# A change to a kernel

A Trainium2 kernel in Tile. Each change is traced through the code before it is run; then its result is given, and at the end why.

## The inputs

From the reference program:

~~~python
D_MODEL = 1024
BATCH = 1
SEQ = 256
DEPTH = 1
D_PLE = 256
RWKV_WIDTH = D_MODEL // 2
RWKV_HEAD = 64
RWKV_HEADS = RWKV_WIDTH // RWKV_HEAD
DECAY_LORA = 64
AAA_LORA = 64
GATE_LORA = 128
GN_EPS = RWKV_HEAD * 1e-5
DIFF_WIDTH = D_MODEL // 2
DIFF_HEADS = 4
DIFF_HEAD_DIM = DIFF_WIDTH // DIFF_HEADS // 2
SUBLN_EPS = 1e-5
Q_BLOCK = 128
D_FF = 4 * D_MODEL
NORM_EPS = 1e-6
RWKV_COLS = 3 * RWKV_WIDTH + DECAY_LORA + AAA_LORA + GATE_LORA
ATTN_COLS = 3 * DIFF_WIDTH
GATE_COLS = 2 * D_MODEL
IN_COLS = RWKV_COLS + ATTN_COLS + GATE_COLS
DEPTH_2 = 2
HEAD_DIM = 64
N_HEADS = D_MODEL // HEAD_DIM
D_MIX = N_HEADS * HEAD_DIM
H_A = N_HEADS // 2
H_B = N_HEADS - H_A
H_C = N_HEADS // 2
H_D = N_HEADS - H_C
D_FF_2 = 256 * ((8 * D_MODEL + 3 * 256 - 1) // (3 * 256))
FFN_RES_WEIGHT = 0.5
MOBA_BLOCK = 256
MOBA_TOPK = 3
MOBA_Q_BLOCK = 64
DILATED_BRANCHES = ((128, 1), (512, 4), (2048, 16))
ROPE_THETA = 10000.0
RMS_EPS = 1e-6
N_EVEN = (DEPTH_2 + 1) // 2
def setup_inputs(seed=0):
    out = dict(first_inputs(seed))
    for name, value in second_inputs(seed + 1).items():
        if name != "x":
            out[name + "_2"] = value
    return out
def setup_inputs(seed=0):
    import zlib
    import numpy as np
    out = dict(_drawn_inputs(seed))
    spreads = {}
    factors = {'rwkv_w2': 8.0,
     'rwkv_a0': 3.825,
     'rwkv_a2': 4.428,
     'rwkv_k_k': 7.146,
     'rwkv_k_a': 3.362,
     'rwkv_lnx_w': 3.559,
     'rwkv_lnx_b': 8.0,
     'lam_k1': 2.771,
     'lam_k2': 4.343,
     'norm_ple_g': 8.0,
     'norm_ffn1_2': 4.858,
     'norm_mix_2': 3.583,
     'g_q_b_2': 8.0,
     'g_k_b_2': 8.0,
     'b_f_2': 3.969,
     'g_q_c_2': 8.0,
     'g_k_c_2': 22.07,
     'g_q_d_2': 24.315,
     'g_k_d_2': 23.197,
     'norm_ffn2_2': 5.701}
    for name, (base, spread) in spreads.items():
        noise = np.random.default_rng([zlib.crc32(name.encode()), seed]).standard_normal(out[name].shape)
        drawn = base * np.exp(spread * noise) if base else spread * noise
        out[name] = jnp.asarray(drawn.astype(out[name].dtype))
    for name, factor in factors.items():
        out[name] = (out[name] * factor).astype(out[name].dtype)
    return out
~~~

## The kernel

This version passes the check below. Parts that the changes do not touch are left out, as marked.

~~~python
from contextlib import ExitStack
import concourse.bass as bass
import concourse.tile as tile
from concourse import mybir
from concourse._compat import with_exitstack
F32 = mybir.dt.float32
F32R = mybir.dt.float32r
BF16 = mybir.dt.bfloat16
I32 = mybir.dt.int32
U8 = mybir.dt.uint8
AF = mybir.ActivationFunctionType
ALU = mybir.AluOpType
AX = mybir.AxisListType
PSUM = bass.MemoryType.PSUM
SEQ = 256
D = 1024
DFF2 = 2816
FF_CHUNKS = [512, 512, 512, 256, 512, 512]
NEG = -1.0e30
KAPPA = 0.6065306597126334
LAMBDA_INIT = 0.8 - 0.6 * 1.0
_C = {}
# ... lines 23 to 31 left out
NCONST = _o
# ... lines 33 to 35 left out
    def put(name, a):
        o, w = _C[name]
        c[:, o:o + w] = a
# ... lines 39 to 65 left out
    cs = np.cos(ang.astype(np.float64)).astype(np.float32)
# ... lines 67 to 72 left out
HOLD_UNITS = 6
class Mark:
    def __init__(self):
        self.done, self.at, self.res = False, 0.0, None
class Side(Mark):
    def __init__(self, gen):
        Mark.__init__(self)
        self.gen, self.due, self.wait = gen, 0.0, ()
class Weave:
    def __init__(self):
        self.t, self.sides = 0.0, []
        self.credit, self.share, self.most = 0.0, 1.2, 1.0
    def earn(self, us):
        self.credit = min(self.most, self.credit + us * self.share)
    def due(self, s):
        at = s.due
        for m in s.wait:
            if not m.done:
                return 1e30
            at = max(at, m.at)
        return at
# ... lines 94 to 104 left out
        s.wait, s.due = (), self.t
# ... lines 106 to 109 left out
    def finish(self, m, lat):
        m.done, m.at = True, self.t + lat
    def spawn(self, gen):
        s = Side(gen)
        self.step(s)
        if not s.done:
            self.sides.append(s)
        return s
    def pump(self, free=False):
        while free or self.credit > 0:
            s = min(self.sides, key=self.due, default=None)
            if s is None or self.due(s) > self.t:
                return
            self.step(s)
    def until(self, cond):
        if not cond():
            self.pump(True)
        while not cond():
            self.t = max(self.t, min(self.due(s) for s in self.sides))
            assert self.t < 1e29, "a stream waits for itself"
            self.pump(True)
    def need(self, m):
        self.until(lambda: m.done)
        self.t = max(self.t, m.at)
        return m.res
class Slots:
    def __init__(self, W, pool, tag, shape, n):
        self.W, self.pool, self.tag, self.shape = W, pool, tag, shape
        self.free = [(0.0, i) for i in range(n)]
    def pop(self):
        at, i = min(self.free)
        self.free.remove((at, i))
        self.W.t = max(self.W.t, at)
        return i, self.pool.tile(self.shape, F32, name=self.tag, tag=f"{self.tag}{i}", bufs=1)
    def put(self, i, lat):
        self.free.append((self.W.t + lat, i))
    def get(self, keep=lambda: 0):
        while len(self.free) <= keep() or min(self.free)[0] > self.W.t:
            yield 0.2
        return self.pop()
    def take(self):
        self.W.until(lambda: self.free)
        return self.pop()
class Ker:
    def __init__(self, ctx, tc, d):
# ... lines 155 to 158 left out
        self.const = ctx.enter_context(tc.tile_pool(name="const", bufs=1))
        self.xp = ctx.enter_context(tc.tile_pool(name="xp", bufs=1))
        self.act = ctx.enter_context(tc.tile_pool(name="act", bufs=2))
        self.ps = ctx.enter_context(tc.tile_pool(name="ps", bufs=1, space=PSUM))
        self.banks = Slots(self.W, self.ps, "b", [128, 512], 8)
        self.quota, self.held = 2, 0
        self.x = [self.xp.tile([128, D], F32, name=f"x{t}") for t in range(2)]
        self.pre = None
        self.holds = []
    def make_ident(self):
        nc = self.nc
        self.ident = self.const.tile([128, 128], F32, name="ident")
        nc.sync.dma_start(out=self.ident, in_=self.cst("ident"))
        self.identb = self.const.tile([128, 128], BF16, name="identb")
        nc.vector.tensor_copy(out=self.identb, in_=self.ident)
    def bank(self):
        i, t = self.banks.take()
        self.held += 1
        return i, t
    def drop(self, b, lat=1.0):
        self.held -= 1
        self.banks.put(b[0], lat)
    def sbank(self):
        return (yield from self.banks.get(lambda: max(0, self.quota - self.held)))
    def sdrop(self, b, lat=1.0):
        self.banks.put(b[0], lat)
    def mm(self, out, lhsT, rhs, start, stop, skip=False):
        n, m = 1, 1
        for s in rhs.shape[1:]:
            n *= s
        for s in lhsT.shape[1:]:
            m *= s
        if rhs.dtype == F32:
            ns = 53 if lhsT.shape[0] <= 32 else 2 * max(n, m) / 1.2
        else:
            ns = max(n / 2.4, m / 1.2)
        self.W.t += ns * 1e-3
        self.nc.tensor.matmul(out=out, lhsT=lhsT, rhs=rhs, start=start, stop=stop, skip_group_check=skip)
    def tr(self, out, src):
        self.W.t += 0.109
        self.nc.tensor.transpose(out=out, in_=src, identity=self.ident)
    def mm3(self, out, lhs, rhs, first, last):
        t = self.W.t
        self.mm(out, lhs[0], rhs[0], first, False)
        self.mm(out, lhs[0], rhs[1], False, False)
        self.mm(out, lhs[1], rhs[0], False, last)
        self.W.earn(self.W.t - t)
        self.W.pump()
    def cst(self, name, a=0, w=None):
        o, n = _C[name]
        w = n if w is None else w
        return self.d["consts"][:, o + a:o + a + w]
    def ctile(self, pool, name):
        t = pool.tile([128, _C[name][1]], F32, name=f"c_{name}", tag=f"c_{name}", bufs=1)
        self.nc.sync.dma_start(out=t, in_=self.cst(name))
        return t
    def bf_const(self, pool, name, stage="stage"):
        n = _C[name][1]
        b = pool.tile([128, n], BF16, name=f"cb_{name}", tag=f"cb_{name}", bufs=1)
        for a in range(0, n, 256):
            w = min(256, n - a)
            t = pool.tile([128, 256], F32, name="stage", tag=stage, bufs=2)
            self.nc.sync.dma_start(out=t[:, :w], in_=self.cst(name, a, w))
            self.nc.vector.tensor_copy(out=b[:, a:a + w], in_=t[:, :w])
        return b
    def bcast_row(self, pool, name, n, tag):
        t = pool.tile([128, n], F32, name=f"row_{tag}", tag=tag, bufs=1)
        self.nc.sync.dma_start(out=t, in_=self.d[name].to_broadcast([128, n]))
        return t
    def open_weights(self, ctx, src, index, raw_bufs, hl_bufs):
        self.unit = unit = UNIT
        self.wsrc, self.index = src, index
        self.rawp = ctx.enter_context(self.tc.tile_pool(name=f"raw{unit}", bufs=raw_bufs))
        self.hls = [(ctx.enter_context(self.tc.tile_pool(name=f"hl{unit}", bufs=hl_bufs)), hl_bufs)]
        self.turn = 0
    def more_weights(self, ctx, bufs):
        self.hls.append((ctx.enter_context(self.tc.tile_pool(name="hlx", bufs=bufs)), bufs))
    def wunit(self, src):
        nc = self.nc
        n = src.shape[1]
        raw = self.rawp.tile([128, self.unit], F32, tag="raw", name="raw")
# ... lines 240 to 246 left out
        hi = pool.tile([128, self.unit], F32R, tag="hi", name="hi")
        lo = pool.tile([128, self.unit], F32R, tag="lo", name="lo")
        self.split(hi[:, :n], lo[:, :n], raw[:, :n], True)
        return hi, lo
    def wblock(self, key):
        u0, kt, n = self.index[key]
        per = min(kt, self.unit // n)
        out = []
        for k0 in range(0, kt, per):
            k1 = min(kt, k0 + per)
            hi, lo = self.wunit(self.wsrc[u0 + k0 // per, :, :(k1 - k0) * n])
            out += [(hi[:, i * n:(i + 1) * n], lo[:, i * n:(i + 1) * n]) for i in range(k1 - k0)]
        return out
    def split(self, hi, lo, src, weights=False):
        self.nc.scalar.activation(out=hi, in_=src, func=AF.Copy)
        i = self.nc.vector.tensor_tensor(out=lo, in0=src, in1=hi.bitcast(F32), op=ALU.subtract)
        if weights:
            for h in self.holds:
                h[1] -= 1
                if -HOLD_UNITS <= h[1] < 0:
                    self.tc.add_manual_dep(i.ins, h[0], mybir.DependencyInfo(mybir.DependencyClass.NoSync, mybir.DependencyReason.DATA), reason="behind a norm")
    def hold(self, inst, skip):
        self.holds = [h for h in self.holds if h[1] >= -HOLD_UNITS] + [[inst.ins.name, skip]]
    def pin_exp_ln(self):
        self.pre = self.tc.keep_in_program_order(self.nc.scalar.preload_act_table_set("natural_log_exp_and_others")).ins
    def act_pinned(self, **kw):
        with self.tc.issue_after(self.pre):
            self.nc.scalar.activation(**kw)
    def rsqrt(self, pool, m, n, tag):
        nc = self.nc
        i = pool.tile([128, n], I32, name=f"rsi_{tag}", tag=f"rsi_{tag}")
        mh = pool.tile([128, n], F32, name=f"rsh_{tag}", tag=f"rsh_{tag}")
        a = pool.tile([128, n], F32, name=f"rsa_{tag}", tag=f"rsa_{tag}")
# ... lines 280 to 291 left out
    def mean_sq(self, x, tag, junk=None):
        if junk is None:
            junk = self.act.tile([128, D], F32, name="h", tag="h", bufs=4)
        ss = self.act.tile([128, 2], F32, name="ss", tag=f"ss{tag}")
        for s in range(2):
            c = slice(s * 512, s * 512 + 512)
            self.nc.scalar.activation(out=junk[:, c], in_=x[:, c], func=AF.Square, scale=D ** -0.5, accum_out=ss[:, s:s + 1])
        return ss, junk
    def rstd(self, ss, tag):
        m = self.act.tile([128, 1], F32, name="ms", tag=f"ms{tag}")
        self.nc.vector.tensor_scalar(out=m, in0=ss[:, 0:1], scalar1=ss[:, 1:2], scalar2=1e-6, op0=ALU.add, op1=ALU.add)
        return self.rsqrt(self.act, m, 1, tag)
    def norm(self, t, g, dst=None, lat=6.0, skip=None):
        if dst is None:
            dst = [self.act.tile([128, 8, 128], F32R, name=n, tag=n) for n in ("hTh", "hTl")]
        ss, h = self.mean_sq(self.x[t], "x")
        r = self.rstd(ss, "x")
        s = self.W.spawn(self.norm_rest(self.x[t], r, g, h, dst, lat, skip))
        s.res = dst
        return s
    def norm_rest(self, x, r, g, h, dst, lat, skip=None):
        for s in range(2):
            c = slice(s * 512, s * 512 + 512)
            i = self.nc.vector.scalar_tensor_tensor(out=h[:, c], in0=x[:, c], scalar=r, in1=g[:, c], op0=ALU.mult, op1=ALU.mult)
        if skip is not None:
            self.hold(i, skip)
        for s in range(2):
            yield lat if s == 0 else 0.3
            yield from self.flip4(h[:, s * 512:s * 512 + 512], dst[0][:, s * 4:s * 4 + 4], dst[1][:, s * 4:s * 4 + 4])
        return 1.6
    def flip4(self, src, hi, lo):
        n = src.shape[1] // 128
        b = yield from self.sbank()
        p = b[1]
        for i in range(n):
            self.tr(p[:, i * 128:(i + 1) * 128], src[:, i * 128:(i + 1) * 128])
        self.split(hi, lo, p[:, :n * 128].rearrange("p (a b) -> p a b", b=128))
        self.sdrop(b, 1.6)
    def flip_side(self, src, hi, lo, lat, wait=()):
        def gen():
            if wait:
                yield wait
            yield lat
            yield from self.flip4(src, hi, lo)
            return 1.6
        s = self.W.spawn(gen())
        s.res = (hi, lo)
        return s
    def mlp(self, pool, hT, names, i, chunks, kind, res, after):
# ... lines 341 to 345 left out
        for ci, w in enumerate(chunks):
# ... lines 347 to 350 left out
            for t, j in order:
# ... lines 352 to 356 left out
                if j == 0:
                    a[t] = pool.tile([128, 512], F32, tag="a", name="a", bufs=4)[:, :w]
                    nc.scalar.activation(out=a[t], in_=p, func=AF.Silu if kind == "swiglu" else AF.Relu)
                if j == nw - 1:
                    nc.vector.tensor_tensor(out=a[t], in0=a[t], in1=p, op=ALU.mult)
                    th = pool.tile([128, 4, 128], F32R, tag="aTh", name="aTh", bufs=5)
                    tl = pool.tile([128, 4, 128], F32R, tag="aTl", name="aTl", bufs=5)
# ... lines 364 to 391 left out
    def attn_consts(self, pool, layer):
        nc = self.nc
        A = self.A = {"causal": self.bf_const(pool, "causal")}
# ... lines 395 to 406 left out
        for g, pair in gains.items():
            if pair not in made:
                r = pool.tile([128, 2, 64], F32, name="grow", tag=f"grow{len(made)}", bufs=1)
# ... lines 410 to 414 left out
        if layer == 1:
            self.fbias = pool.tile([128, 8], F32, name="fbias", tag="fbias", bufs=1)
# ... lines 417 to 419 left out
        for t in range(2):
            st = pool.tile([128, 256], F32, name="stage", tag="stage", bufs=2)
# ... lines 422 to 424 left out
            gc = pool.tile([128, 2, 64], F32, name="gc", tag=f"gc{t}", bufs=1)
            gs = pool.tile([128, 2, 64], F32, name="gs", tag=f"gs{t}", bufs=1)
# ... lines 427 to 431 left out
    def qk_norm(self, pool, p, t, rope, gain, out):
        nc = self.nc
        sq = pool.tile([128, 512], F32, name="sq", tag="sq", bufs=2)
        nc.scalar.activation(out=sq, in_=p, func=AF.Square, scale=0.125)
        ss = pool.tile([128, 8], F32, name="qss", tag="qss")
# ... lines 437 to 439 left out
        qn = pool.tile([128, 512], F32, name="qn", tag="qn", bufs=2)
        v8 = lambda x: x.rearrange("p (h d) -> p h d", d=64)
        nc.vector.tensor_tensor(out=v8(qn), in0=v8(p), in1=r.unsqueeze(2).to_broadcast([128, 8, 64]), op=ALU.mult)
        for i in range(2):
# ... lines 444 to 449 left out
            b = pool.tile([128, 4, 64], F32, name="rb", tag="rb")
# ... lines 451 to 455 left out
    def forget_sums(self, pool, ps):
        nc = self.nc
        lf = []
        for t in range(2):
            x = pool.tile([128, 8], F32, name="fx", tag="fx")
            nc.vector.tensor_tensor(out=x, in0=ps(t), in1=self.fbias, op=ALU.add)
            e = pool.tile([128, 8], F32, name="fe", tag="fe")
            nc.scalar.activation(out=e, in_=x, func=AF.Abs)
            self.act_pinned(out=e, in_=e, func=AF.Exp, scale=-1.0)
            self.act_pinned(out=e, in_=e, func=AF.Ln, bias=1.0)
            l = pool.tile([128, 8], F32, name="lf", tag="lf")
            nc.vector.scalar_tensor_tensor(out=l, in0=x, scalar=0.0, in1=e, op0=ALU.min, op1=ALU.subtract)
            lf.append(l)
        yield 5.0
        b = yield from self.sbank()
        for t in range(2):
            p = b[1][:, t * 8:t * 8 + 8]
            if t:
                self.mm(p, self.A["ones"], lf[0], True, False)
            self.mm(p, self.A["tril"], lf[t], t == 0, True)
            c = pool.tile([128, 8], F32, name="cf", tag=f"cf{t}", bufs=1)
            n = pool.tile([128, 8], F32, name="ncf", tag=f"ncf{t}", bufs=1)
# ... lines 478 to 480 left out
        self.sdrop(b)
    def qk_side(self, pool, kind, g, t, b, qkT):
        nc = self.nc
        p = b[1]
        tok = slice(t * 128, t * 128 + 128)
        i, qk = yield from self.w2.get()
        if kind == "stick":
# ... lines 488 to 491 left out
        elif kind == "forget":
            qa = qk.rearrange("p (h d) -> p h d", d=66)
            self.qk_norm(pool, p, t, False, self.gain[g], qa[:, :, 0:64])
            self.sdrop(b, 5.5)
            one = self.A["ones"][:, 0:4]
# ... lines 497 to 503 left out
            for j in range(2):
                tb = yield from self.sbank()
                tr = tb[1][:66]
                for k in range(4):
# ... lines 508 to 523 left out
    def out_side(self, o, dst):
        b = yield from self.sbank()
        for k in range(2):
            self.tr(b[1][:, k * 128:(k + 1) * 128], o[:, k * 128:(k + 1) * 128])
        dst(b[1][:, :256].rearrange("p (a b) -> p a b", b=128))
        self.sdrop(b, 1.6)
    def softmax_side(self, pool, t, wait, lhs, rhs, vm, mask, cnt, dst):
# ... lines 531 to 533 left out
        l = pool.tile([128, 4], F32, name="l", tag="l", bufs=4)
        P, held = {}, []
        for par in range(2):
# ... lines 537 to 541 left out
            m = pool.tile([128, 2], F32, name="m", tag="m", bufs=4)
# ... lines 543 to 560 left out
        PT = {}
# ... lines 562 to 576 left out
        rl = pool.tile([128, 4], F32, name="rl", tag="rl", bufs=4)
# ... lines 578 to 582 left out
        av = ab[1][:, :256].rearrange("p (h d) -> p h d", d=64)
# ... lines 584 to 588 left out
        o = pool.tile([128, 256], F32, name="o", tag="o", bufs=3)
# ... lines 590 to 594 left out
    def stick_side(self, pool, h, ab, wait, kT, qT, vm):
        nc, mm = self.nc, self.mm
# ... lines 597 to 603 left out
        e = pool.tile([128, 384], F32, name="e", tag="e", bufs=2)
        nc.scalar.activation(out=e, in_=z, func=AF.Abs)
        self.act_pinned(out=e, in_=e, func=AF.Exp, scale=-1.0)
        self.act_pinned(out=e, in_=e, func=AF.Ln, bias=1.0)
# ... lines 608 to 616 left out
        self.act_pinned(out=w[:, :384], in_=z, func=AF.Exp)
# ... lines 618 to 621 left out
        vs = slice(h * 64, h * 64 + 64)
# ... lines 623 to 626 left out
    def stick_group(self, pool, wait, kT, qT, vm, dst):
# ... lines 628 to 632 left out
        for t in range(2):
            o = pool.tile([128, 256], F32, name="o", tag="o", bufs=3)
# ... lines 635 to 641 left out
    def attn_layer(self, pool, hT, layer, after):
# ... lines 643 to 648 left out
        oT = pool.tile([128, 6, 256], F32, name="oT", tag="oT", bufs=1)
# ... lines 650 to 652 left out
        def values(g):
# ... lines 654 to 656 left out
            for t in range(2):
# ... lines 658 to 661 left out
                v = pool.tile([128, 256], F32, name="v", tag="v", bufs=5)
# ... lines 663 to 671 left out
        def queries(g, i):
# ... lines 673 to 675 left out
            if kind == "forget":
                qkT = [pool.tile([128, 4, 256], F32, name="qkT", tag="qkT", bufs=4) for _ in range(2)]
            else:
                qkT = [pool.tile([128, 4, 256], F32, name="qkT", tag="qkT", bufs=4)]
# ... lines 680 to 715 left out
        for t in range(2):
            oTs.append([self.act.tile([128, 8, 128], F32R, name=n, tag=n) for n in ("hTh", "hTl")])
# ... lines 718 to 725 left out
        def out(t, s, ks):
            c = slice(s * 512, s * 512 + 512)
            if (t, s) not in acc:
                acc[t, s] = self.bank()
            p = acc[t, s][1]
            for k in ks:
                self.mm3(p, (oTs[t][0][:, k], oTs[t][1][:, k]), (wo[k][0][:, c], wo[k][1][:, c]), k == 0, k == 7)
            if 7 in ks:
                nc.vector.tensor_tensor(out=self.x[t][:, c], in0=self.x[t][:, c], in1=p, op=ALU.add)
                self.drop(acc[t, s], 1.0)
# ... lines 736 to 748 left out
GROUPS = (2, 3, 0, 1)
ATTN_ORDER = (("qk", 2), ("v", 2), ("qk", 3), ("qk", 0), ("v", 3), ("qk", 1), ("v", 0), ("v", 1))
UNIT = 1024
def ffn_plan(names, i, chunks):
    out, off = [], 0
    for ci, w in enumerate(chunks):
        for n in names[:-1]:
            out.append(((n, i, ci), (0, D), [(off, off + w)]))
        out.append(((names[-1], i, ci), (off, off + w), [(0, D)]))
        off += w
    return out
# ... lines 760 to 774 left out
def second_plan():
    out = []
    for layer in range(2):
        out += ffn_plan(F1, layer, FF_CHUNKS) + attn_plan(layer) + ffn_plan(F2, layer, FF_CHUNKS)
    return out
def weight_index(plan):
    index, u = {}, 0
    for key, (r0, r1), cols in plan:
        kt, n = (r1 - r0) // 128, sum(b - a for a, b in cols)
        index[key] = (u, kt, n)
        per = min(kt, UNIT // n)
        u += -(-kt // per)
    return index, u
# ... lines 788 to 796 left out
        per = min(kt, UNIT // n)
# ... lines 798 to 801 left out
def gain_rows(K, name, i):
    t = K.act.tile([128, D], F32, name="grow", tag="h", bufs=4)
    K.nc.sync.dma_start(out=t, in_=K.d[name][i:i + 1, :].to_broadcast([128, D]))
    return t
FIRST_ROWS = [("rwkv_mu", 14), ("rwkv_w0", 4), ("rwkv_a0", 4), ("rwkv_k_k", 4), ("rwkv_k_a", 4), ("rwkv_r_k", 4)]
MIX_ORDER = (("at", 0), ("gt", 0), ("at", 1), ("at", 2), ("gt", 1), ("at", 3), ("gt", 2), ("gt", 3))
# ... lines 808 to 825 left out
def first_plan():
    out = ffn_plan(("w_ff1", "w_ff2"), 0, FF1_CHUNKS)
    out.append((("w_ple", 0, 0), (0, 256), [(0, D)]))
    out.append((("w_ple_gate", 0, 0), (0, D), [(0, D)]))
    return out
def tok(t):
    return slice(t * 128, t * 128 + 128)
class Mix:
    def __init__(self, K, pool):
        self.K, self.pool, self.nc, self.W = K, pool, K.nc, K.W
        self.f1 = lambda n, tag="f1", bufs=4: pool.tile([128, 256], F32, name=n, tag=tag, bufs=bufs)
        self.one = lambda n, shape, dt=F32: pool.tile(shape, dt, name=n, tag=n, bufs=1)
    def setup(self):
        K, nc, d = self.K, self.nc, self.K.d
        one = self.one
# ... lines 841 to 843 left out
        self.col = {}
# ... lines 845 to 851 left out
        self.w2a2 = one("w2a2", [128, 512])
# ... lines 853 to 869 left out
        self.Y = one("Y", [128, 2, 8, 64])
        nc.gpsimd.memset(self.Y, 0.0)
    def setup_late(self):
        K, nc, d = self.K, self.nc, self.K.d
        self.alibi = K.bf_const(self.pool, "alibi", "pa")
# ... lines 875 to 879 left out
        for i in range(2):
# ... lines 881 to 884 left out
            nc.vector.tensor_reduce(out=e[:, i:i + 1], in_=st[:, 128:192], axis=AX.X, op=ALU.add)
        K.act_pinned(out=e, in_=e, func=AF.Exp)
        self.nlam = self.one("nlam", [128, 1])
        nc.vector.scalar_tensor_tensor(out=self.nlam, in0=e[:, 1:2], scalar=-LAMBDA_INIT, in1=e[:, 0:1], op0=ALU.add, op1=ALU.subtract)
    def feat2(self, key, hT):
        K = self.K
        w = K.wblock(key)
        b = K.bank()
        for i in range(2):
            c = slice(i * 128, i * 128 + 128)
            for k in range(8):
                K.mm3(b[1][:, i * 256:i * 256 + 256], (w[k][0][:, c], w[k][1][:, c]), (hT[0][:, k], hT[1][:, k]), k == 0, k == 7)
        K.held -= 1
        return b
    def shift(self, p, i, *tag):
        nc = self.nc
        c = self.f1("c", *tag)
        nc.scalar.activation(out=c, in_=p, func=AF.Copy, scale=self.omm[:, i:i + 1])
        nc.vector.scalar_tensor_tensor(out=c[:, 1:256], in0=p[:, 0:255], scalar=self.col["rwkv_mu"][:, i:i + 1], in1=c[:, 1:256], op0=ALU.mult, op1=ALU.add)
        return c
    def lora(self, b):
        K, nc, pool = self.K, self.nc, self.pool
        wa = self.shift(b[1][:, 0:256], 12)
        gd = self.shift(b[1][:, 256:512], 13)
        K.sdrop(b, 1.8)
        sgd = self.one("sgd", [128, 256])
        tw = self.f1("tw")
        nc.scalar.activation(out=tw[0:64], in_=wa[0:64], func=AF.Tanh)
        nc.scalar.activation(out=sgd, in_=gd, func=AF.Sigmoid)
        self.sigs, self.aas = [], []
        yield 2.5
        for j in range(4):
            cs = slice(j * 128, j * 128 + 128)
            p = yield from K.sbank()
            K.mm(p[1][:, 0:256], self.w2a2[0:64, cs], tw[0:64], True, True)
            sig = pool.tile([128, 256], F32, name="sig", tag="sig", bufs=4)
            nc.scalar.activation(out=sig, in_=p[1][:, 0:256], func=AF.Sigmoid, bias=self.col["rwkv_w0"][:, j:j + 1])
            K.mm(p[1][:, 256:512], self.w2a2[64:128, cs], wa[64:128], True, True)
            a = pool.tile([128, 256], F32, name="a", tag="aa", bufs=4)
            nc.scalar.activation(out=a, in_=p[1][:, 256:512], func=AF.Sigmoid, bias=self.col["rwkv_a0"][:, j:j + 1])
            K.sdrop(p)
            self.sigs.append(sig)
            self.aas.append(a)
        K.pin_exp_ln()
        self.gt = K.x[1].rearrange("p (t f) -> p t f", t=2)
        for t in range(2):
            p = yield from K.sbank()
            K.mm(p[1], sgd[:, tok(t)], self.g2, True, True)
            nc.scalar.activation(out=self.gt[:, t], in_=p[1], func=AF.Copy)
            K.sdrop(p)
        return 1.0
    def prepare(self, j, b, lora):
        K, nc, pool, f1 = self.K, self.nc, self.pool, self.f1
# ... lines 938 to 941 left out
        kk = f1("kk", "pq", 2)
        nc.scalar.activation(out=kk, in_=k, func=AF.Square, scale=self.col["rwkv_k_k"][:, j:j + 1])
        yield 2.5
        yield [lora] + self.prep[:max(0, j - 1)]
        sig, a = self.sigs[j], self.aas[j]
        cs = f1("cs", "pcs", 2)
        nc.vector.tensor_tensor_scan(out=cs, data0=self.reset, data1=sig, initial=0.0, op0=ALU.mult, op1=ALU.add)
        pb = yield from K.sbank()
        pss = pb[1][:, 0:256]
        K.mm(pss, self.bones, kk, True, True)
        rn = kk
        sq = f1("sq", "pa", 2)
        nc.vector.tensor_scalar(out=sq, in0=pss, scalar1=1e-24, scalar2=2.0 ** 30, op0=ALU.max, op1=ALU.mult)
        K.act_pinned(out=rn, in_=sq, func=AF.Ln)
        K.act_pinned(out=rn, in_=rn, func=AF.Exp, scale=-0.5, bias=self.ln15)
        P = pool.tile([128, 4, 65], F32, name="P", tag="Pd", bufs=2)
        nc.vector.memset(P[:, :, 0:1], 1.0)
        K.act_pinned(out=P[:, :, 1:65], in_=c4(cs), func=AF.Exp, scale=-KAPPA)
        ip = cs
        K.act_pinned(out=ip, in_=ip, func=AF.Exp, scale=KAPPA)
# ... lines 962 to 967 left out
        AR = self.AR[j]
# ... lines 969 to 972 left out
        BK = pool.tile([128, 512], F32, name="BK", tag="BK", bufs=2)
# ... lines 974 to 1003 left out
    def bs(c):
        return slice(64, 128) if c % 2 == 0 else slice(0, 64)
    def inverse(self, H, wait):
        K, nc, G, pool = self.K, self.nc, self.G, self.pool
        U, L, X, Y, Q = (pool.tile([128, 8, 32], F32, name=n, tag=f"inv{n}", bufs=1) for n in "ULXYQ")
        quad = [slice(32 * q, 32 * q + 32) for q in range(4)]
# ... lines 1010 to 1013 left out
        for q in range(4):
            for c in range(2):
                g = G[quad[q], hs, 2 * c + (1 if q < 2 else 0), 32 * (q % 2):32 * (q % 2) + 32]
                eng = nc.vector if c else nc.gpsimd
                eng.tensor_tensor(out=v(U)[quad[q], c], in0=g, in1=self.up4[quad[q]].unsqueeze(1).to_broadcast([32, 4, 32]), op=ALU.mult)
        nc.vector.transpose(out=L, in_=U)
        nc.gpsimd.tensor_tensor(out=X, in0=L, in1=bc(self.i32), op=ALU.add)
        yield 2.5
        b = yield from K.sbank()
        reg = [b[1][:, i * 256:i * 256 + 256].rearrange("p (i t) -> p i t", t=32) for i in range(2)]
        def product(out, lhs, rhs):
            for i in range(8):
                for q in (0, 2, 1, 3):
                    K.mm(out[quad[q], i], lhs(q, i), rhs(q, i), True, True)
        c_of = lambda q, i: 2 * (i // 4) + (1 if q < 2 else 0)
        gl = lambda q, i: G[quad[q], 4 * H + i % 4, c_of(q, i), 32 * (q % 2):32 * (q % 2) + 32]
        at = lambda T: (lambda q, i: T[quad[q], i])
        product(reg[0], at(U), at(L))
        nc.vector.tensor_tensor(out=X, in0=reg[0], in1=X, op=ALU.add)
        yield 0.8
        product(reg[1], at(U), at(X))
        nc.vector.tensor_tensor(out=X, in0=reg[1], in1=bc(self.i32), op=ALU.add)
        nc.vector.transpose(out=Y, in_=X)
        yield 0.9
        for lv in range(3):
            product(reg[0], gl, at(X))
            nc.scalar.activation(out=Q, in_=reg[0], func=AF.Copy)
            yield 0.8
            product(reg[1], at(Y), at(Q))
            nc.vector.copy_predicated(out=X, mask=bc(self.lvl[:, lv]), data=reg[1])
            nc.vector.transpose(out=Y, in_=X)
            yield 1.3
        for p in (0, 2):
            for i in range(8):
                K.mm(reg[0][quad[p + 1], i], G[quad[p], 4 * H + i % 4, c_of(p, i), 32:64], X[quad[p], i], True, True)
            nc.scalar.activation(out=Q[quad[p + 1]], in_=reg[0][quad[p + 1]], func=AF.Copy)
            nc.gpsimd.tensor_copy(out=self.Y[quad[p], :, hs, 0:32], in_=v(Y)[quad[p]])
            nc.gpsimd.tensor_copy(out=self.Y[quad[p + 1], :, hs, 32:64], in_=v(Y)[quad[p + 1]])
        yield 0.8
        for p in (0, 2):
            for i in range(8):
                K.mm(reg[1][quad[p], i], Q[quad[p + 1], i], Y[quad[p + 1], i], True, True)
            nc.vector.tensor_copy(out=self.Y[quad[p], :, hs, 32:64], in_=v(reg[1])[quad[p]])
        K.sdrop(b)
        return 1.0
    def values(self, jj, b):
        K, nc = self.K, self.nc
        c = [self.shift(b[1][:, i * 256:i * 256 + 256], 8 + 2 * jj + i) for i in range(2)]
        K.sdrop(b, 1.8)
        yield 2.2
        p = yield from K.sbank()
        tr = p[1].rearrange("p (t j f) -> p t j f", t=2, j=2)
        for i in range(2):
            for t in range(2):
                K.tr(tr[:, t, i], c[i][:, tok(t)])
        f = slice(jj * 256, jj * 256 + 256)
        for t in range(2):
            nc.scalar.activation(out=self.vt[:, t, f], in_=tr[:, t].rearrange("p j f -> p (j f)"), func=AF.Copy)
        K.sdrop(p, 1.2)
        for c in range(4):
            s = slice(64 * (c % 2), 64 * (c % 2) + 64)
            nc.gpsimd.tensor_copy(out=self.UV[s, c, f], in_=self.vt[s, c // 2, f])
        return 2.5
    def chain(self, H, wait):
        nc, K, G, bs, UV, Y, pool = self.nc, self.K, self.G, self.bs, self.UV, self.Y, self.pool
        S = None
# ... lines 1080 to 1082 left out
        js = (2 * H, 2 * H + 1)
        f = slice(H * 256, H * 256 + 256)
        flat = lambda s, jj: s[:, jj].rearrange("p a v -> p (a v)")
        yield wait
        for c in range(4):
            b = bs(c)
            A = yield from K.sbank()
            r, u = A[1][:, 0:256], A[1][:, 256:512]
            def mix(out, part, cols, first):
                for jj, j in enumerate(js):
                    for hp in range(2):
                        h = 2 * j + hp
                        K.mm(out[part, jj * 128 + hp * 64:jj * 128 + hp * 64 + 64], G[:, h, c, cols * 64:cols * 64 + 64], UV[:, c, h * 64:h * 64 + 64], jj == 0 and hp == 0, True, True)
                    if S is not None:
                        K.mm(out[part, jj * 128:jj * 128 + 128], self.AR[j][:, c, cols], flat(S, jj), False, True, True)
            mix(r, b, 0, True)
            rhs = pool.tile([128, 256], F32, name="rhs", tag=f"rhs{H}", bufs=1)
# ... lines 1100 to 1104 left out
            K.sdrop(A, 1.0)
            yield 0.9
            if c % 2 == 0:
                B = yield from K.sbank()
                y = B[1][:, 256:512]
            if c < 3:
                p = B[1][:, 0:256].rearrange("p (j v) -> p j v", v=128)
# ... lines 1112 to 1114 left out
                for hp in range(2):
                    hs = slice(hp * 64, hp * 64 + 64)
                    dst, src = Sn[hs, :, hp], p[hs, :, hp * 64:hp * 64 + 64]
                    pcb = self.pc[hs, 2 * H:2 * H + 2, c].unsqueeze(2).to_broadcast([64, 2, 64])
# ... lines 1119 to 1123 left out
            mix(y, slice(64 * (c % 2), 64 * (c % 2) + 64), 1, False)
            if c < 3:
                S = Sn
# ... lines 1127 to 1131 left out
    def tail(self, y, t, H, f):
        K, nc, pool = self.K, self.nc, self.pool
        v4 = lambda x: x.rearrange("p (h d) -> p h d", d=64)
        bc = lambda x: x.unsqueeze(2).to_broadcast([128, 4, 64])
        yc = self.oa[t, H] = pool.tile([128, 256], F32, name="oa", tag="sig", bufs=4)
# ... lines 1137 to 1139 left out
        mean = pool.tile([128, 4], F32, name="mean", tag="mean")
        nc.vector.tensor_reduce(out=mean, in_=v4(y), axis=AX.X, op=ALU.add)
        nc.vector.tensor_scalar(out=mean, in0=mean, scalar1=1.0 / 64, scalar2=None, op0=ALU.mult)
        nc.vector.tensor_tensor(out=v4(yc), in0=v4(y), in1=bc(mean), op=ALU.subtract)
        nc.scalar.activation(out=sq, in_=yc, func=AF.Square, scale=0.125)
        var = pool.tile([128, 4], F32, name="var", tag="var")
        nc.vector.tensor_reduce(out=var, in_=v4(sq), axis=AX.X, op=ALU.add)
        nc.vector.tensor_scalar(out=var, in0=var, scalar1=64e-5, scalar2=None, op0=ALU.add)
        r = K.rsqrt(pool, var, 4, "gn")
# ... lines 1149 to 1151 left out
        nc.vector.tensor_tensor(out=yc, in0=yc, in1=self.gt[:, t, f], op=ALU.mult)
    def diff_qk(self, b, t, qkT, v):
        K, nc = self.K, self.nc
        qk = self.f1("qk", "dq", 4)
# ... lines 1156 to 1160 left out
        yield 1.2
        tr = yield from K.sbank()
        for i in range(2):
            K.tr(tr[1][:, i * 128:i * 128 + 128], qk[:, i * 128:i * 128 + 128])
        nc.scalar.activation(out=qkT[:, :, tok(t)], in_=tr[1][:, :256].rearrange("p (a b) -> p a b", a=2), func=AF.Copy)
        K.sdrop(tr, 0.8)
        return 0.8
    def diff_head(self, h, wait, qkT, vs):
        K, nc, pool = self.K, self.nc, self.pool
        yield wait
        l = pool.tile([128, 4], F32, name="dl", tag="dl", bufs=2)
        P = []
        for c in range(2):
            b = yield from K.sbank()
            s = b[1]
            cs = slice(c * 64, c * 64 + 64)
            pp = pool.tile([128, 384], F32, name="dP", tag="dP", bufs=3)
            for t in range(2):
                a, n = 128 * t, 128 * (t + 1)
                o = s[:, a:a + n]
                K.mm(o, qkT[cs, 0, tok(t)], qkT[cs, 1, 0:n], True, False)
                K.mm(o, K.identb, self.alibi[:, h * 256 + 256 - n:h * 256 + 256], False, True)
                m = pool.tile([128, 1], F32, name="dm", tag="dm", bufs=4)
                nc.vector.tensor_reduce(out=m, in_=o, axis=AX.X, op=ALU.max, negate=True)
                K.act_pinned(out=pp[:, a:a + n], in_=o, func=AF.Exp, bias=m, accum_out=l[:, 2 * t + c:2 * t + c + 1])
            K.sdrop(b, 2.2)
            P.append(pp)
        rl = pool.tile([128, 4], F32, name="drl", tag="drl", bufs=2)
        nc.vector.reciprocal(out=rl, in_=l)
        ra = pool.tile([128, 2], F32, name="dra", tag="dra", bufs=2)
# ... lines 1191 to 1194 left out
        yield 4.2
        tr = yield from K.sbank()
        for i in range(3):
            K.tr(tr[1][:, i * 128:i * 128 + 128], P[0][:, i * 128:i * 128 + 128])
        PT = pool.tile([128, 384], F32, name="dPT", tag="dPT", bufs=2)
        nc.scalar.activation(out=PT, in_=tr[1][:, :384], func=AF.Copy)
        K.sdrop(tr, 0.8)
        yield 0.9
        b = yield from K.sbank()
        av = b[1]
        for t in range(2):
            if h % 2 == 0:
                self.ob[t, h // 2] = pool.tile([128, 256], F32, name="ob", tag="aa", bufs=4)
            for k in range(t + 1):
                K.mm(av[:, tok(t)], PT[:, (t + k) * 128:(t + k) * 128 + 128], vs[k], k == 0, k == t)
            nc.vector.tensor_scalar(out=self.ob[t, h // 2][:, h % 2 * 128:h % 2 * 128 + 128], in0=av[:, tok(t)], scalar1=rl[:, 2 * t:2 * t + 1], scalar2=None, op0=ALU.mult)
        K.sdrop(b, 1.0)
        return 0.9
    def diff_norm(self, t):
        K, nc, pool = self.K, self.nc, self.pool
        v2 = lambda x: x.rearrange("p (h d) -> p h d", d=128)
        sq = pool.tile([128, 512], F32, name="dsq", tag="BK", bufs=2)
        for i in range(2):
            nc.scalar.activation(out=sq[:, i * 256:i * 256 + 256], in_=self.ob[t, i], func=AF.Square, scale=128 ** -0.5)
        ss = pool.tile([128, 4], F32, name="dss", tag="dss", bufs=2)
        nc.vector.tensor_reduce(out=ss, in_=v2(sq), axis=AX.X, op=ALU.add)
        nc.vector.tensor_scalar(out=ss, in0=ss, scalar1=1e-5, scalar2=None, op0=ALU.add)
        r = K.rsqrt(pool, ss, 4, "ds")
# ... lines 1223 to 1226 left out
    def project(self, w, oT, gate, t):
        K, nc = self.K, self.nc
        hi, lo = oT
        for s in range(2):
            c = slice(s * 512, s * 512 + 512)
            b = K.bank()
            for k in range(4):
                K.mm3(b[1], (hi[:, k], lo[:, k]), (w[k][0][:, c], w[k][1][:, c]), k == 0, k == 3)
            nc.vector.tensor_tensor(out=gate[t][:, c], in0=gate[t][:, c], in1=b[1], op=ALU.mult)
            K.drop(b, 1.2)
    def first_part(self, x_in):
        K, nc, W, one, pool = self.K, self.nc, self.W, self.one, self.pool
# ... lines 1239 to 1246 left out
        AR = [K.act.tile([128, 2, 4, 2, 64], F32, name="AR", tag="hTh") for _ in range(2)]
        BKt = [K.act.tile([128, 2, 4, 128], F32, name="BKt", tag="hTl") for _ in range(2)]
# ... lines 1249 to 1251 left out
        self.G = one("G", [128, 8, 4, 128])
# ... lines 1253 to 1272 left out
        self.g = [[K.act.tile([128, D], F32, name="gate", tag="h", bufs=4) for _ in range(2)] for _ in range(2)]
        for step, i in MIX_ORDER:
# ... lines 1275 to 1285 left out
            qkT = pool.tile([128, 2, 256], F32, name="qkT", tag="qkT", bufs=2)
            vs, qks = [], []
            for t in range(2):
# ... lines 1289 to 1292 left out
                v = pool.tile([128, 128], F32, name="dv", tag="dv", bufs=4)
# ... lines 1294 to 1298 left out
        oT = [[K.act.tile([128, 8, 128], F32R, name=n, tag=n) for n in ("hTh", "hTl")] for _ in range(2)]
# ... lines 1300 to 1317 left out
    def second_part(self, x_in, after):
        K, nc, W = self.K, self.nc, self.W
        K.quota = 4
# ... lines 1321 to 1323 left out
        for t in range(2):
# ... lines 1325 to 1327 left out
            h = K.act.tile([128, 8, 128], F32R, name="hTh", tag="hTh")
            l = K.act.tile([128, 8, 128], F32R, name="hTl", tag="hTl")
# ... lines 1330 to 1346 left out
SMALL_FIRST = ["norm_mix_g", "norm_mlp_g", "norm_ple_g", "rwkv_lnx_w", "rwkv_lnx_b", "lam_q1", "lam_k1", "lam_q2", "lam_k2", "diff_subln_g"]
SMALL_SECOND = ["norm_ffn1_2", "norm_mix_2", "norm_ffn2_2", "g_q_b_2", "g_k_b_2", "b_f_2", "g_q_c_2", "g_k_c_2", "g_q_d_2", "g_k_d_2"]
def small_inputs(inputs):
    import numpy as np
    out = {n: np.ascontiguousarray(inputs[n]) for n in SMALL_FIRST + SMALL_SECOND}
    out["final_norm_g"] = np.ascontiguousarray(inputs["final_norm_g"]).reshape(1, D)
    for n in ("rwkv_w2", "rwkv_a2", "rwkv_g2", "p"):
        out[n] = np.ascontiguousarray(np.asarray(inputs[n]).reshape(np.asarray(inputs[n]).shape[-2:]))
    out["fv"] = np.ascontiguousarray(np.concatenate([np.asarray(inputs[n]).reshape(w, 128).T for n, w in FIRST_ROWS], 1))
    return out
def ple_values(K, pool):
# ... lines 1358 to 1360 left out
    for t in range(2):
        pt = pool.tile([128, 256], F32, name="pin", tag="pin", bufs=2)
        nc.sync.dma_start(out=pt, in_=K.d["p"][tok(t), :])
        hi = pool.tile([128, 2, 128], F32R, name="pTh", tag="pTh", bufs=2)
        lo = pool.tile([128, 2, 128], F32R, name="pTl", tag="pTl", bufs=2)
        flips.append(K.flip_side(pt, hi, lo, 3.0))
        outs.append(pool.tile([128, D], F32, name="pw", tag="pw", bufs=2))
    def run(t):
        hi, lo = W.need(flips[t])
        for s in range(2):
            c = slice(s * 512, s * 512 + 512)
            b = K.bank()
            for k in range(2):
                K.mm3(b[1], (hi[:, k], lo[:, k]), (w[k][0][:, c], w[k][1][:, c]), k == 0, k == 1)
            nc.scalar.activation(out=outs[t][:, c], in_=b[1], func=AF.Copy)
            K.drop(b)
        return outs[t]
    return run
def ple(K, pool, hT, after):
    nc, W = K.nc, K.W
    K.quota = 4
    pw = ple_values(K, pool)
    w = K.wblock(("w_ple_gate", 0, 0))
    gt = [pool.tile([128, D], F32, name="pg", tag="pg", bufs=2) for _ in range(2)]
    def gate(t):
        h = W.need(hT[t])
        for s in range(2):
            c = slice(s * 512, s * 512 + 512)
            b = K.bank()
            for k in range(8):
                K.mm3(b[1], (h[0][:, k], h[1][:, k]), (w[k][0][:, c], w[k][1][:, c]), k == 0, k == 7)
            nc.scalar.activation(out=gt[t][:, c], in_=b[1], func=AF.Sigmoid)
            K.drop(b)
    def add(t, o):
        for s in range(2):
            c = slice(s * 512, s * 512 + 512)
            nc.vector.tensor_tensor(out=gt[t][:, c], in0=gt[t][:, c], in1=o[:, c], op=ALU.mult)
            nc.vector.tensor_tensor(out=K.x[t][:, c], in0=K.x[t][:, c], in1=gt[t][:, c], op=ALU.add)
        after(t)
# ... lines 1400 to 1404 left out
def final_norm(K, pool, t, g3, g4):
    nc, x = K.nc, K.x[t]
    y = pool.tile([128, D], F32, name="y", tag="y", bufs=2)
# ... lines 1408 to 1413 left out
    m = K.act.tile([128, 1], F32, name="msg", tag="msg")
    r2 = K.act.tile([128, 1], F32, name="r2", tag="r2")
# ... lines 1416 to 1420 left out
    dst = [K.act.tile([128, 8, 128], F32R, name=n, tag=n) for n in ("hTh", "hTl")]
# ... lines 1422 to 1425 left out
def gain_rows(K, name, i, pool=None):
    t = (pool or K.act).tile([128, D], F32, name="grow", tag=f"g{name}" if pool else "h", bufs=1 if pool else 4)
    K.nc.sync.dma_start(out=t, in_=K.d[name][i:i + 1, :].to_broadcast([128, D]))
    return t
SKIPS = {"mix": (3, 8), "mlp": (3, 8), "ple": (3, 8), "ffn": (3, 8), "attn": (3, 8)}
PHASES = []
for _l in range(2):
    PHASES += [("ffn", F1, _l, "norm_ffn1_2"), ("attn", None, _l, "norm_mix_2"), ("ffn", F2, _l, "norm_ffn2_2")]
def second_block(K, out, hT, phases=PHASES):
    tc, nc = K.tc, K.nc
    for n, (kind, names, layer, _) in enumerate(phases):
# ... lines 1437 to 1439 left out
        def after(t):
            if nxt:
                new.append(K.norm(t, g, skip=SKIPS[kind][t]))
            else:
                nc.sync.dma_start(out=out[t * 128:(t + 1) * 128, :], in_=K.x[t])
        with tc.tile_pool(name=f"ph{n}", bufs=2) as pool:
# ... lines 1446 to 1450 left out
def full_plan():
    return mix_plan() + first_plan() + second_plan()
@with_exitstack
def kernel_body(ctx: ExitStack, tc: tile.TileContext, d, out):
    index, _ = weight_index(full_plan())
    K = Ker(ctx, tc, d)
    K.open_weights(ctx, d["w"], index, 3, 5)
    with tc.tile_pool(name="mix", bufs=2) as pool:
# ... lines 1459 to 1466 left out
    with tc.tile_pool(name="mlp", bufs=2) as pool:
        K.mlp(pool, hT, ("w_ff1", "w_ff2"), 0, FF1_CHUNKS, "relu2", 1.0, lambda t: hP.append(K.norm(t, g2, skip=SKIPS["mlp"][t])))
    hF = []
    with tc.tile_pool(name="ple", bufs=2) as pool:
# ... lines 1471 to 1474 left out
def kernel(**inputs):
# ... lines 1476 to 1484 left out
    for name, a in given.items():
        arrays[f"in_{name}_dram"] = a
        d[name] = nc.dram_tensor(f"in_{name}_dram", a.shape, _mybir.dt.from_np(a.dtype), kind="ExternalInput").ap()
    out = nc.dram_tensor("out_0_dram", (SEQ, D), F32, kind="ExternalOutput").ap()
# ... lines 1489 to 1493 left out
~~~

## The check

Each version is built for the chip and then run in the instruction-level simulator with its race detector on. The run must end, and the outputs must be finite and agree with the reference within bounds. A version can fail by a data race, a semaphore race, a deadlock, NaN or inf, wrong values, a read of memory that it has not written, or a refusal by the build. The simulator fills memory that was never written with NaN and refuses most reads of bytes that still belong to an earlier tile. Tile gives a tile its slot at its first write; tiles of one tag take their slots in the order in which the code first writes them, while other ready work may be reordered; a deadlock over slots is found when the kernel is built. The race detector takes semaphore waits and drains, with what follows from them, as order. Queue order serves between TensorE's matmuls and transposes, except in the row-tile case below; on another engine it does not order a compute instruction's write after an earlier compute instruction's read, whatever the distance. It also counts as data races, when nothing orders them, two engines on one PSUM bank and 32-partition quadrant, reads included; two matmuls from different row tiles of one tiling mode into one bank and quadrant; and two Pool instructions in which different Q7 cores both read or both write the same 16 partitions, the cores being counted from each operand's start partition. A wait on an engine's compute instruction covers its earlier compute instructions. Most reads of SBUF or PSUM bytes last written under another tensor's name are refused, padding included.

## Change 1, to the kernel above

~~~diff
--- before.py
+++ after.py
@@ -473,6 +473,8 @@
             if t:
                 self.mm(p, self.A["ones"], lf[0], True, False)
             self.mm(p, self.A["tril"], lf[t], t == 0, True)
+        for t in range(2):
+            p = b[1][:, t * 8:t * 8 + 8]
             c = pool.tile([128, 8], F32, name="cf", tag=f"cf{t}", bufs=1)
             n = pool.tile([128, 8], F32, name="ncf", tag=f"ncf{t}", bufs=1)
             nc.vector.tensor_copy(out=c, in_=p)
@@ -913,18 +915,24 @@
         nc.scalar.activation(out=sgd, in_=gd, func=AF.Sigmoid)
         self.sigs, self.aas = [], []
         yield 2.5
-        for j in range(4):
-            cs = slice(j * 128, j * 128 + 128)
-            p = yield from K.sbank()
-            K.mm(p[1][:, 0:256], self.w2a2[0:64, cs], tw[0:64], True, True)
-            sig = pool.tile([128, 256], F32, name="sig", tag="sig", bufs=4)
-            nc.scalar.activation(out=sig, in_=p[1][:, 0:256], func=AF.Sigmoid, bias=self.col["rwkv_w0"][:, j:j + 1])
-            K.mm(p[1][:, 256:512], self.w2a2[64:128, cs], wa[64:128], True, True)
-            a = pool.tile([128, 256], F32, name="a", tag="aa", bufs=4)
-            nc.scalar.activation(out=a, in_=p[1][:, 256:512], func=AF.Sigmoid, bias=self.col["rwkv_a0"][:, j:j + 1])
-            K.sdrop(p)
-            self.sigs.append(sig)
-            self.aas.append(a)
+        for i in (0, 2):
+            pz = yield from K.sbank()
+            pa = yield from K.sbank()
+            for j in (i, i + 1):
+                cs = slice(j * 128, j * 128 + 128)
+                o = slice((j - i) * 256, (j - i) * 256 + 256)
+                K.mm(pz[1][:, o], self.w2a2[0:64, cs], tw[0:64], True, True)
+                K.mm(pa[1][:, o], self.w2a2[64:128, cs], wa[64:128], True, True)
+            for j in (i, i + 1):
+                o = slice((j - i) * 256, (j - i) * 256 + 256)
+                sig = pool.tile([128, 256], F32, name="sig", tag="sig", bufs=4)
+                nc.scalar.activation(out=sig, in_=pz[1][:, o], func=AF.Sigmoid, bias=self.col["rwkv_w0"][:, j:j + 1])
+                a = pool.tile([128, 256], F32, name="a", tag="aa", bufs=4)
+                nc.scalar.activation(out=a, in_=pa[1][:, o], func=AF.Sigmoid, bias=self.col["rwkv_a0"][:, j:j + 1])
+                self.sigs.append(sig)
+                self.aas.append(a)
+            K.sdrop(pz, 1.5)
+            K.sdrop(pa, 1.5)
         K.pin_exp_ln()
         self.gt = K.x[1].rearrange("p (t f) -> p t f", t=2)
         for t in range(2):
@@ -1043,16 +1051,18 @@
             nc.vector.copy_predicated(out=X, mask=bc(self.lvl[:, lv]), data=reg[1])
             nc.vector.transpose(out=Y, in_=X)
             yield 1.3
+        for i in range(8):
+            for p in (0, 2):
+                K.mm(reg[0][quad[p + 1], i], G[quad[p], 4 * H + i % 4, c_of(p, i), 32:64], X[quad[p], i], True, True)
         for p in (0, 2):
-            for i in range(8):
-                K.mm(reg[0][quad[p + 1], i], G[quad[p], 4 * H + i % 4, c_of(p, i), 32:64], X[quad[p], i], True, True)
             nc.scalar.activation(out=Q[quad[p + 1]], in_=reg[0][quad[p + 1]], func=AF.Copy)
             nc.gpsimd.tensor_copy(out=self.Y[quad[p], :, hs, 0:32], in_=v(Y)[quad[p]])
             nc.gpsimd.tensor_copy(out=self.Y[quad[p + 1], :, hs, 32:64], in_=v(Y)[quad[p + 1]])
         yield 0.8
+        for i in range(8):
+            for p in (0, 2):
+                K.mm(reg[1][quad[p], i], Q[quad[p + 1], i], Y[quad[p + 1], i], True, True)
         for p in (0, 2):
-            for i in range(8):
-                K.mm(reg[1][quad[p], i], Q[quad[p + 1], i], Y[quad[p + 1], i], True, True)
             nc.vector.tensor_copy(out=self.Y[quad[p], :, hs, 32:64], in_=v(reg[1])[quad[p]])
         K.sdrop(b)
         return 1.0
@@ -1102,13 +1112,9 @@
             for i in range(4):
                 K.mm(u[b, i * 64:i * 64 + 64], Y[b, c // 2, 4 * H + i], rhs[b, i * 64:i * 64 + 64], True, True)
             nc.vector.tensor_copy(out=UV[b, c, f], in_=u[b])
-            K.sdrop(A, 1.0)
             yield 0.9
-            if c % 2 == 0:
-                B = yield from K.sbank()
-                y = B[1][:, 256:512]
             if c < 3:
-                p = B[1][:, 0:256].rearrange("p (j v) -> p j v", v=128)
+                p = A[1][:, 0:256].rearrange("p (j v) -> p j v", v=128)
                 for jj, j in enumerate(js):
                     K.mm(p[:, jj], self.BKt[j][:, c], UV[:, c, j * 128:j * 128 + 128], True, True)
                 Sn = states[c % 2]
@@ -1121,6 +1127,10 @@
                         nc.vector.tensor_tensor(out=dst, in0=dst, in1=pcb, op=ALU.mult)
                     else:
                         nc.vector.tensor_tensor(out=dst, in0=src, in1=pcb, op=ALU.mult)
+            K.sdrop(A, 1.4)
+            if c % 2 == 0:
+                B = yield from K.sbank()
+                y = B[1][:, 0:256]
             mix(y, slice(64 * (c % 2), 64 * (c % 2) + 64), 1, False)
             if c < 3:
                 S = Sn
@@ -1177,12 +1187,13 @@
             pp = pool.tile([128, 384], F32, name="dP", tag="dP", bufs=3)
             for t in range(2):
                 a, n = 128 * t, 128 * (t + 1)
-                o = s[:, a:a + n]
-                K.mm(o, qkT[cs, 0, tok(t)], qkT[cs, 1, 0:n], True, False)
-                K.mm(o, K.identb, self.alibi[:, h * 256 + 256 - n:h * 256 + 256], False, True)
+                K.mm(s[:, a:a + n], qkT[cs, 0, tok(t)], qkT[cs, 1, 0:n], True, False)
+                K.mm(s[:, a:a + n], K.identb, self.alibi[:, h * 256 + 256 - n:h * 256 + 256], False, True)
+            for t in range(2):
+                a, n = 128 * t, 128 * (t + 1)
                 m = pool.tile([128, 1], F32, name="dm", tag="dm", bufs=4)
-                nc.vector.tensor_reduce(out=m, in_=o, axis=AX.X, op=ALU.max, negate=True)
-                K.act_pinned(out=pp[:, a:a + n], in_=o, func=AF.Exp, bias=m, accum_out=l[:, 2 * t + c:2 * t + c + 1])
+                nc.vector.tensor_reduce(out=m, in_=s[:, a:a + n], axis=AX.X, op=ALU.max, negate=True)
+                K.act_pinned(out=pp[:, a:a + n], in_=s[:, a:a + n], func=AF.Exp, bias=m, accum_out=l[:, 2 * t + c:2 * t + c + 1])
             K.sdrop(b, 2.2)
             P.append(pp)
         rl = pool.tile([128, 4], F32, name="drl", tag="drl", bufs=2)
@@ -1203,10 +1214,11 @@
         b = yield from K.sbank()
         av = b[1]
         for t in range(2):
+            for k in range(t + 1):
+                K.mm(av[:, tok(t)], PT[:, (t + k) * 128:(t + k) * 128 + 128], vs[k], k == 0, k == t)
+        for t in range(2):
             if h % 2 == 0:
                 self.ob[t, h // 2] = pool.tile([128, 256], F32, name="ob", tag="aa", bufs=4)
-            for k in range(t + 1):
-                K.mm(av[:, tok(t)], PT[:, (t + k) * 128:(t + k) * 128 + 128], vs[k], k == 0, k == t)
             nc.vector.tensor_scalar(out=self.ob[t, h // 2][:, h % 2 * 128:h % 2 * 128 + 128], in0=av[:, tok(t)], scalar1=rl[:, 2 * t:2 * t + 1], scalar2=None, op0=ALU.mult)
         K.sdrop(b, 1.0)
         return 0.9
~~~

### Trace

1. The hunks, in order.
- H1 `forget_sums`: both groups' matmuls into `b[1][:, t*8:t*8+8]` now precede the copies to `cf{t}` and `ncf{t}`.
- H2 `lora`: two banks, `pz` and `pa`, per pair of j; matmuls first, then Sigmoids into tags `sig` and `aa` (bufs=4).
- H3 `inverse`: the loops over `p` and `i` are swapped for the last two products into `reg[0]` and `reg[1]`; the copies follow.
- H4 `chain`: `p` moves from `B[1][:, 0:256]` to `A[1][:, 0:256]`; `sdrop(A)` comes later; `B` is taken later; `y` moves to `B[1][:, 0:256]`.
- H5 `diff_head` scores: matmuls for t=0,1 into bank `s` precede the max and Exp.
- H6 `diff_head` values: matmuls into `av` precede the scaling into `ob`.

2. H1. The order is: tril·lf[0] with start into columns 0:8; ones·lf[0] with start into 8:16; tril·lf[1] without start into 8:16. Does the second start harm columns 0:8? The Trainium skill, "PSUM — Partial Sum Buffer", states that a first matmul clears the written-bits of the bank on the quadrants it writes and leaves the data readable. The t=0 group is closed by then and nothing adds to 0:8 again. The second loop rebuilds `p` for each t, so the copies read their own columns.

3. H2, banks. `pz` takes only `self.w2a2[0:64, cs]` with `tw[0:64]`, which is row tile 0. `pa` takes only `self.w2a2[64:128, cs]` with `wa[64:128]`, row tile 64. Trip i=0: j=0 writes columns 0:256 and j=1 writes 256:512 of each bank; trip i=2 does the same for j=2,3 on fresh tiles. Each 512-column fp32 bank therefore sees one row tile, and every matmul is `True, True`. The appends to `sigs` and `aas` keep the order 0..3, and each tag still gets four tiles. Could holding `pz` while waiting for `pa` stall the generator schedule? `get` waits until more banks are free than `quota - held`. With 8 banks and quota 2 there is room unless other sides hold banks while waiting on `lora`. In `prepare`, `sbank` follows the wait on `lora`; the release of its argument `b` lies in lines left out.

4. H3, first product. `quad[q]` is partitions 32q to 32q+32. For i=0: p=0 reads rows 0:32 and writes `reg[0]` partitions 32:64, columns 0:32; p=2 reads rows 64:96 and writes partitions 96:128. Trips i=4 and i=7 repeat this at columns 128:160 and 224:256. The two row tiles share a bank but never a quadrant: quadrant 1 gets only row tile 0, and quadrant 3 only row tile 64.

Earlier writes to these quadrants came from other row tiles: `product(reg[1], at(Y), at(Q))` wrote quadrant 1 from rows 32:64. Are they ordered? The new matmuls read `X`, which `copy_predicated(out=X, ..., data=reg[1])` writes after reading all of `reg[1]`. The wait passes through VectorE.

5. H3, second product. p=0 reads `Q[quad[1]]` and `Y[quad[1]]` (rows 32:64) and writes quadrant 0; p=2 reads rows 96:128 and writes quadrant 2. The first product touched quadrants 1 and 3 only. The earlier writers of quadrants 0 and 2 are the level products, ordered through `X`, the first product and the ScalarE copy into `Q`. Both halves of `Q` are written before use. The Pool copies keep their former relative order, with ScalarE copies between them in the code, and each reads and writes the same `quad`.

6. H4, the row tiles in bank A. For c=0, `b = bs(0)` is 64:128. `mix(r, b, 0, True)` writes partitions 64:128, columns 0:256, from operands on all 128 rows. `u[b, ...]` is written from `Y[b]` and `rhs[b]`, rows 64:128, at columns 256:512. The new `K.mm(p[:, jj], self.BKt[j][:, c], UV[:, c, ...], True, True)` writes all four quadrants at columns 0:128 and 128:256, from 128 rows.

Does it race the `u` matmuls or the reader of `r`? It reads `UV[:, c]`, whose half `b` is written by `nc.vector.tensor_copy(out=UV[b, c, f], in_=u[b])`, with `f` covering both `js` columns. That copy reads the whole of `u[b]`, so it waits for the four `u` matmuls. Those read `rhs`, which is made from `r` in lines left out. The chain runs `r`, `rhs`, `u`, `UV`, `p`, so `r` is consumed before it is overwritten. Trip c=1 mirrors this on 0:64, and c=2 repeats c=0. At c=3 the block is skipped and `K.sdrop(A, 1.4)`, outside `if c < 3`, still runs. Every printed use of `A` precedes the drop, and `A` is a fresh tile each trip.

7. H4, written-bits in `y`. In `mix` the start flag is `jj == 0 and hp == 0`; `first` is unused. For c=0 the writes are to partitions 0:64: columns 0:64 with start, which clears quadrants 0 and 1; columns 64:128 overwrite on clear bits; columns 128:192 and 192:256 likewise. `S` is None on this trip. For c=1, partitions 64:128: the start clears quadrants 2 and 3, the G products overwrite, and the `AR`·`flat(S, jj)` product adds onto set bits over 128 columns. With `p` gone, nothing else writes `B`. `y` persists from even c to odd c. The consumer and the drop of `B` (old lines 1127 to 1131) are left out. `B` is taken after `A` is returned, so the most banks a chain holds is still two.

8. H5. t=0 writes columns 0:128 and t=1 writes 128:384, which are disjoint and inside 512. The sequence per c is: qk with start (rows `cs`, 64 rows), alibi through `K.identb` (128 rows), qk with start, alibi. Do row tiles collide now that no reader sits between the groups? Both qk matmuls use the same `cs`, since each c takes its own bank. Both alibi matmuls use the full array. The check counts different row tiles of one tiling mode, and each mode has a single tile here, so TensorE queue order serves. Group t=0 is closed before the second start. The Trainium skill, "PSUM — Partial Sum Buffer", states that matmuls start and complete in program order. The VectorE max of t=1 and the ScalarE Exp of t=0 share the bank; Tile serializes two engines on one bank of a tile. The `dm` tag keeps its write order.

9. H6. t=0, k=0 uses `PT` 0:128 into columns 0:128; t=1 uses `PT` 128:256 with start and 256:384 accumulating, into 128:256. All use 128 rows. The `ob` tiles are first written in t order as before, and both groups' matmuls into `av` now precede the scaling into `ob`, so its wait on an `aa` slot blocks no matmul of this head.

10. Space and schedule. No SBUF tile is added. The changed latencies alter the interleaving of sides, and with it can alter the order of first writes in shared tags such as `sig`. That could form a slot cycle at build, but no printed line produces one, and `first_part` is partly left out.

11. Weighing. No certain fault was found. The riskiest new access is `p` overwriting `r` in bank A, closed by `nc.vector.tensor_copy(out=UV[b, c, f], in_=u[b])`. Next is the mixed-tiling run in H5, closed by one bank per `cs`. A race or a slot deadlock from the new interleaving remains possible. The forecast is a pass.

Verdict before the run: it passes the check (chance of passing: 77 in 100).

### Result

The version passed the check.

## Why change 1 passed

A near version failed with a data race:

~~~text
PsumBankConflict: PSUM bank conflict (core 0): PE WRITE(b_294) and the earlier PE WRITE(b_294) both use PSUM bank 6, partitions 0-31, and nothing orders them: the earlier instruction is PE instruction #89 and engine PE is only synchronized with PE instructions through #64. PSUM collision: two Tensor Engine matmuls from different row tiles (stationary operands at SBUF partitions 0 and 64, tiling mode 64x128) write the same PSUM bank quadrant (partitions 0-127 and 0-127) without ordering. The PE array runs different row tiles of one tiling mode concurrently; on trn2 this is NRT error 1004 (PSUM_COLLISION) at 4 or more fp32 columns per matmul and silently wrong sums at 1-2 columns.
[cut]
~~~

From that version to this one:

~~~diff
--- before.py
+++ after.py
@@ -916,16 +916,22 @@
         self.sigs, self.aas = [], []
         yield 2.5
-        for j in range(4):
-            cs = slice(j * 128, j * 128 + 128)
-            p = yield from K.sbank()
-            K.mm(p[1][:, 0:256], self.w2a2[0:64, cs], tw[0:64], True, True)
-            K.mm(p[1][:, 256:512], self.w2a2[64:128, cs], wa[64:128], True, True)
-            sig = pool.tile([128, 256], F32, name="sig", tag="sig", bufs=4)
-            nc.scalar.activation(out=sig, in_=p[1][:, 0:256], func=AF.Sigmoid, bias=self.col["rwkv_w0"][:, j:j + 1])
-            a = pool.tile([128, 256], F32, name="a", tag="aa", bufs=4)
-            nc.scalar.activation(out=a, in_=p[1][:, 256:512], func=AF.Sigmoid, bias=self.col["rwkv_a0"][:, j:j + 1])
-            K.sdrop(p)
-            self.sigs.append(sig)
-            self.aas.append(a)
+        for i in (0, 2):
+            pz = yield from K.sbank()
+            pa = yield from K.sbank()
+            for j in (i, i + 1):
+                cs = slice(j * 128, j * 128 + 128)
+                o = slice((j - i) * 256, (j - i) * 256 + 256)
+                K.mm(pz[1][:, o], self.w2a2[0:64, cs], tw[0:64], True, True)
+                K.mm(pa[1][:, o], self.w2a2[64:128, cs], wa[64:128], True, True)
+            for j in (i, i + 1):
+                o = slice((j - i) * 256, (j - i) * 256 + 256)
+                sig = pool.tile([128, 256], F32, name="sig", tag="sig", bufs=4)
+                nc.scalar.activation(out=sig, in_=pz[1][:, o], func=AF.Sigmoid, bias=self.col["rwkv_w0"][:, j:j + 1])
+                a = pool.tile([128, 256], F32, name="a", tag="aa", bufs=4)
+                nc.scalar.activation(out=a, in_=pa[1][:, o], func=AF.Sigmoid, bias=self.col["rwkv_a0"][:, j:j + 1])
+                self.sigs.append(sig)
+                self.aas.append(a)
+            K.sdrop(pz, 1.5)
+            K.sdrop(pa, 1.5)
         K.pin_exp_ln()
         self.gt = K.x[1].rearrange("p (t f) -> p t f", t=2)
~~~

The weak place is `lora`. The change issues the matmuls before their Sigmoids, and the two kinds come from different row tiles: `self.w2a2[0:64, cs]` and `self.w2a2[64:128, cs]`, each writing all 128 partitions.

The deciding rule is in the message and in the Trainium skill, "PSUM — Partial Sum Buffer", which agree. Matmuls from different row tiles of one tiling mode must not write one bank and quadrant unordered, and disjoint columns do not help. Both give error 1004 from 4 fp32 columns per matmul; these matmuls write 256.

The near version put `K.mm(p[1][:, 0:256], ...)` and `K.mm(p[1][:, 256:512], ...)` back to back in one bank. The message gives no source line. Its stationary operands at partitions 0 and 64, mode 64x128 and the single tile `b_294` fit this pair, and the two versions differ only in `lora`, so it is the one.

The original kernel has the same two matmuls in one bank. There the Sigmoid reading `p[1][:, 0:256]` stands between them: it waits for the first matmul, and Tile's same-bank ordering of two engines likely makes the second wait for it.

This version replaces that wait with `pa = yield from K.sbank()`. `pz` receives only rows 0:64 and `pa` only rows 64:128, so queue order serves within each bank. This version on a chip: not run.

The trace in hindsight. Step 3 decided it: one row tile each for `pz` and `pa`. It did not name the Sigmoid between the two matmuls as the order that the change removes. Step 11 ranked `p` over `r` and the score matmuls as riskiest, while the near version broke in `lora`.

Left-out lines carried step 3 (the release of `b` in `prepare`), step 6 (`rhs` made from `r`), step 7 (the consumer and drop of `B`) and step 10 (`first_part`). The pass settles, for the build and the simulator, the stall doubt of step 3 and the slot cycle and race doubts of steps 10 and 11.

To carry over. When a change groups matmuls ahead of their PSUM readers, list for each bank and quadrant the start partitions of the stationary operands. Where two row tiles of one tiling mode meet, check whether the moved reader was the wait that ordered them.
